# A change to a kernel

A Trainium2 kernel in raw Bass. Each change is traced through the code before it is run; then its result is given, and at the end why.

## The inputs

From the reference program:

~~~python
D_MODEL = 1024
BATCH = 1
SEQ = 512
DEPTH = 1
HEAD_DIM = 64
ATTN_HEADS = 8
ATTN_WIDTH = ATTN_HEADS * HEAD_DIM
ROPE_DIM = HEAD_DIM // 4
ROPE_THETA = 500000.0
DILATED_PATTERNS = ((128, 1), (512, 4), (2048, 16))
HG_HEADS = 4
HG_EXPAND = 128
HG_VDIM = 128
HG_KDIM = HG_HEADS * HG_EXPAND
HG_WIDTH = HG_HEADS * HG_VDIM
HG_CHUNK = 64
MIX_WIDTH = ATTN_WIDTH + HG_WIDTH
IN_SIZES = (ATTN_WIDTH, ATTN_WIDTH, ATTN_WIDTH, HG_KDIM, HG_KDIM, HG_WIDTH, HG_WIDTH)
IN_COLS = sum(IN_SIZES)
D_FF = 2816
EPS = 1e-6
NEG_INF = -1e30
DEPTH_2 = 2
N_HEADS = 8
N_KV = 2
HPG = N_HEADS // N_KV
ATTN_W = N_HEADS * HEAD_DIM
KV_W = N_KV * HEAD_DIM
CONV_CH = D_MODEL - ATTN_W
CONV_W = 3
D_MIX = ATTN_W + CONV_CH
CMP_BLOCK = 32
CMP_STRIDE = 16
CMP_HIDDEN = 256
SEL_BLOCK = 64
SEL_TOPN = 16
WINDOW = 512
WIN_QBLOCK = 128
SEL_QCHUNK = 64
N_EXPERTS = 8
TOP_K = 2
D_FF_EXPERT = 1408
N_DENSE = (DEPTH_2 + 1) // 2
N_MOE = DEPTH_2 // 2
ALPHA = (2 * DEPTH_2) ** 0.25
LN_EPS = 1e-5
def setup_inputs(seed=0):
    out = dict(first_inputs(seed))
    for name, value in second_inputs(seed + 1).items():
        if name != "x":
            out[name + "_2"] = value
    return out
def setup_inputs(seed=0):
    import zlib
    import numpy as np
    out = dict(_drawn_inputs(seed))
    spreads = {}
    factors = {'ffn1_norm': 3.188,
     'q_norm': 8.0,
     'k_norm': 8.0,
     'hg_out_norm': 4.497,
     'ffn2_norm': 5.525,
     'cmp_pos_2': 5.023,
     'cmp_b1_2': 8.0,
     'cmp_b2_2': 8.0}
    for name, (base, spread) in spreads.items():
        noise = np.random.default_rng([zlib.crc32(name.encode()), seed]).standard_normal(out[name].shape)
        drawn = base * np.exp(spread * noise) if base else spread * noise
        out[name] = jnp.asarray(drawn.astype(out[name].dtype))
    for name, factor in factors.items():
        out[name] = (out[name] * factor).astype(out[name].dtype)
    return out
~~~

## The kernel

This version passes the check below. Parts that the changes do not touch are left out, as marked.

~~~python
from contextlib import ExitStack
import numpy as np
import concourse.bass as bass
from concourse import mybir
F32 = mybir.dt.float32
F32R = mybir.dt.float32r
I32 = mybir.dt.int32
U32 = mybir.dt.uint32
ALU = mybir.AluOpType
ACT = mybir.ActivationFunctionType
AX = mybir.AxisListType
P = 128
S = 512
NT = S // P
D = 1024
KD = D // P
FF = 2816 // P
FF_PARTS = (12, 10)
HD = 64
HEADS = 8
SCALE = float(HD) ** -0.5
# ... lines 22 to 29 left out
NE = 8
FE = 1408 // P
CAP = 160
WIDE = 256
TAIL = CAP - P
# ... lines 35 to 44 left out
UPS = 12
NI = UPS + 6
RAWS, SPLITS = 6, 3
# ... lines 48 to 54 left out
    at, col = 0, {}
# ... lines 56 to 94 left out
def build(nc, t, out, stop="all"):
    sizes, first = stream_plan(stop)
    full = stop == "all"
    with ExitStack() as ctx:
# ... lines 99 to 120 left out
        with ExitStack() as mid:
# ... lines 122 to 147 left out
            with ExitStack() as mid2:
# ... lines 149 to 161 left out
                vcz = sb("vcz", [P, 2, 4, HD], on=mid2)
# ... lines 163 to 171 left out
        with ExitStack() as moe:
            gg_hi = sb("gg_hi", [P, FE, P], F32R, on=moe)
            gg_lo = sb("gg_lo", [P, FE, P], F32R, on=moe)
            hm = sb("hm", [P, FE, P], on=moe)
            xtok = sb("xtok", [P, NT, D], on=moe)
            raw_m = sb("raw_m", [P, RAWS, 2 * D], on=moe)
            wmh = sb("wmh", [P, SPLITS, 2 * D], F32R, on=moe)
            wml = sb("wml", [P, SPLITS, 2 * D], F32R, on=moe)
            lastrow = sb("lastrow", [P, 2 * D], on=moe)
            xrow = sb("xrow", [P, D], on=moe)
            xrow_t = sb("xrow_t", [TAIL, D], on=moe)
            xg_hi = sb("xg_hi", [P, KD, P], F32R, on=moe)
            xg_lo = sb("xg_lo", [P, KD, P], F32R, on=moe)
            xg_tail = sb("xg_tail", [P, KD, TAIL], on=moe)
            sil = sb("sil", [P, 2, 256], on=moe)
            sil_tail = sb("sil_tail", [P, 2, HD], on=moe)
            hm_tail = sb("hm_tail", [P, 3, P], on=moe)
            gg_tail = sb("gg_tail", [P, 3, P], on=moe)
            y_rows = sb("y_rows", [P, D], on=moe)
# ... lines 191 to 212 left out
        ps = ctx.enter_context(nc.psum_tensor("ps", [P, 8, S], F32))
# ... lines 214 to 242 left out
        split_base, at = {}, 0
# ... lines 244 to 283 left out
        def spread(c, g, i):
            return slice(g * HD, g * HD + HD), 4 + 2 * (c % 2), slice(i * P, (i + 1) * P), slice(0, (i + 1) * P)
        def recurrent(buf, h):
            return buf[:, h // 2, ITEM + (h % 2) * S:ITEM + (h % 2 + 1) * S]
        def pe_block1_mixer(pe):
# ... lines 289 to 412 left out
            def product(d):
# ... lines 414 to 422 left out
                for j in range(i + 2):
                    tiles = 2 if j <= i else 1
                    for g in range(2):
                        h = 2 * c + g
                        mm = nc.tensor.matmul(ps[g * HD:(g + 1) * HD, 6 + c % 2, (i + 2 - tiles) * P:(i + 2) * P],
                                              vtok[:, h // 4, j, (h % 4) * HD:(h % 4 + 1) * HD],
# ... lines 429 to 768 left out
        def pe_mixer(pe, l):
# ... lines 770 to 811 left out
            for g in range(2):
                for hh in range(2):
                    mm = nc.tensor.matmul(ps[0:NCMP, KEYS + 1, g * HD:(g + 1) * HD], hid[:, 1, hh, g * NCMP:(g + 1) * NCMP],
# ... lines 815 to 818 left out
            for i in range(NT):
                for c in range(4):
                    for part, src in enumerate((qh, ql)):
                        for g in range(2):
                            rows, at = slice(g * HD, g * HD + HD), (i % 2) * 256 + c * 2 * NPAD
# ... lines 824 to 826 left out
            def scores(s):
# ... lines 828 to 833 left out
                for product in range(3):
                    for g in range(2):
                        rows = slice(g * HD, g * HD + HD)
# ... lines 837 to 860 left out
            def product(d):
# ... lines 862 to 868 left out
                for j in range(i + 1):
                    for g in range(2):
                        mm = nc.tensor.matmul(ps[g * HD:(g + 1) * HD, 6 + t % 2, c * P:(c + 2) * P],
                                              vgate[:, j, 128 * b + g * HD:128 * b + (g + 1) * HD],
# ... lines 873 to 875 left out
                if d % 4 == 3:
                    pe.wait_ge(c_copied, t0 + t + 1)
                    for c in range(4):
                        for g in range(2):
                            mm = nc.tensor.matmul(ps[g * HD:(g + 1) * HD, 6 + t % 2, c * P:(c + 1) * P], vcz[:, g, c],
# ... lines 881 to 980 left out
        def dve_mixer(dve, chain, l):
# ... lines 982 to 985 left out
            for j in range(4):
                n = na + j
                ahead(dve_split, n, n % 2, n // 2, ITEM, j, 4)
                if j == 0:
# ... lines 990 to 992 left out
                    for kv in range(2):
# ... lines 994 to 996 left out
                        for g in range(2):
                            src = ps[g * HD:(g + 1) * HD, 4 * (n % 2) + kv].rearrange("p (m c r) -> p c m r", c=8, r=2)
                            for par in range(2):
                                rows = slice(par * HD, par * HD + HD)
                                for ch in range(2):
                                    ins = nc.vector.tensor_tensor(
                                        wnf[rows, 8 * ch:8 * ch + 8, g], src[:, :, ch:ch + NCMP, par],
                                        pos[rows, kv, 8 * ch:8 * ch + 8].unsqueeze(2).to_broadcast([HD, 8, NCMP]), ALU.add)
# ... lines 1005 to 1007 left out
                        if kv:
                            dve.sem_inc(evac_done, 1)
# ... lines 1010 to 1023 left out
            for j in range(4):
# ... lines 1025 to 1027 left out
                if j % 2 == 0:
                    dve.sem_inc(evac_done, 1)
# ... lines 1030 to 1039 left out
                dve.sem_inc(d_hidden, 1)
# ... lines 1041 to 1058 left out
            def conv_out(q):
# ... lines 1060 to 1067 left out
                dve.sem_inc(v_conv, 1)
            half_split(nb + 1, 0)
            dve.wait_ge(d_small, l + 1)
            for g in range(2):
                rows = slice(g * HD, g * HD + HD)
                nc.vector.tensor_scalar(kcf[rows, 0:NCMP], ps[rows, KEYS, g * NCMP:(g + 1) * NCMP], vec(f"cmp_b2k{l}")[rows], None,
                                        ALU.add).then_inc(d_chain, 1)
                for c in range(4):
                    ins = nc.vector.tensor_tensor(vcz[c * 32:c * 32 + NCMP, g, c], ps[0:NCMP, KEYS + 1, g * HD:(g + 1) * HD], b2v,
# ... lines 1077 to 1165 left out
            return cs[:, g].rearrange("p i c n -> p (i c n)")
        m_turned, m_rows, m_logits, m_logits_out, m_folded, m_pair, m_pair_exp, m_picked, m_ranks, m_list = (sem(n) for n in (
            "m_turned", "m_rows", "m_logits", "m_logits_out", "m_folded", "m_pair", "m_pair_exp", "m_picked", "m_ranks", "m_list"))
        tables3, rows_stored = sem("tables3"), sem("rows_stored")
        e_raw = [sem(f"e_raw{i}") for i in range(RAWS)]
        e_hi, e_lo, e_done, e_pick, e_index, e_gidx, e_gather, e_xturn, e_xhi, e_xlo, e_xtail = (sem(n) for n in (
            "e_hi", "e_lo", "e_done", "e_pick", "e_index", "e_gidx", "e_gather", "e_xturn", "e_xhi", "e_xlo", "e_xtail"))
        e_silu, e_glu, e_turn, e_ghi, e_gtail, e_glo, e_next, e_sidx, e_y_act, e_y_dve, e_scatter, e_stored = (sem(n) for n in (
            "e_silu", "e_glu", "e_turn", "e_ghi", "e_gtail", "e_glo", "e_next", "e_sidx", "e_y_act", "e_y_dve", "e_scatter", "e_stored"))
        e_cols, e_empty, e_wide, e_ready = sem("e_cols"), sem("e_empty"), sem("e_wide"), sem("e_ready")
        lastrow_loaded = sem("lastrow_loaded")
        y_loaded = [sem(f"y_loaded{i}") for i in range(NT)]
        f_stat, f_rstd, f_row = sem("f_stat"), sem("f_rstd"), sem("f_row")
        NP_AT = PLAN - 1
        at = 0
        tab = {}
        for name, width in MTAB:
            tab[name] = mtab[:, at:at + width]
            at += width
        iota, upper, ones, iota8, fold = (tab[n] for n in ("iota", "upper", "ones", "iota8", "fold"))
        router = tab["router"].rearrange("p (k e) -> p k e", e=32)
        rows_dram = nc.dram_tensor("token_rows", [S, D], F32, kind="Internal").ap()
        y_dram = nc.dram_tensor("expert_rows", [2 * S + CAP + 8, D], F32, kind="Internal").ap()
        y_quarters = y_dram.rearrange("r (g c) -> (r g) c", g=4)
        def up_size(grp):
            return 256 if grp < 4 else 192
        def ways(j):
            return 4 if j < 2 else 3
        def moe_size(n):
            n %= NI
            return 8 * up_size(n // 2) if n < UPS else D * min(2, FE - 2 * (n - UPS))
        def sp_moe(sp):
            def load(expert, n):
                src = t["moe"][bass.ds(expert * NI + n, 1) if not isinstance(expert, int) else slice(expert * NI + n, expert * NI + n + 1)]
                sp.dma_start(raw_m[:, n % RAWS, 0:moe_size(n)],
                             src.rearrange("o p c -> (o p) c")[:, 0:moe_size(n)]).then_inc(e_raw[n % RAWS], 16)
            sp.wait_ge(evac_done, len(sizes))
            for n in range(RAWS):
                load(0, n)
            sp.dma_start(lastrow[:], t["lastrow"].to_broadcast([P, 2 * D])).then_inc(lastrow_loaded, 16)
            for tt in range(NT):
                sp.wait_ge(m_rows, 2 * tt + 2)
                sp.dma_start(rows_dram[tt * P:(tt + 1) * P], xtok[:, tt]).then_inc(rows_stored, 16)
            for n in range(RAWS, NI):
                sp.wait_ge(e_done, n - RAWS + 1)
                load(0, n)
            sp.wait_ge(m_list, 1)
            passes = sp.value_load(plan[0:1, 0, NP_AT:NP_AT + 1], min_val=NE, max_val=NE + EXTRA)
            with sp.Fori(0, passes - 1) as q:
                expert = sp.value_load(plan[0:1, 1, bass.ds(q + 1, 1)], min_val=0, max_val=NE - 1)
                for n in range(NI):
                    sp.wait_ge(e_done, q * NI + (NI + n - RAWS + 1))
                    load(expert, n)
            last = sp.value_load(plan[0:1, 1, NP_AT:NP_AT + 1], min_val=NE - 1, max_val=NE + EXTRA - 1)
            for n in range(2):
                sp.wait_ge(e_done, last * NI + (NI + n - RAWS + 1))
                sp.sem_inc(e_raw[n], 16)
            sp.wait_ge(e_scatter, passes * 32)
            for tt in range(NT):
                for c in range(2):
                    sp.dma_start(raw_m[:, 2 + tt, c * D:(c + 1) * D],
                                 y_dram[c * S + tt * P:c * S + (tt + 1) * P]).then_inc(y_loaded[tt], 16)
            for tt in range(NT):
                sp.wait_ge(f_row, tt + 1)
                sp.dma_start(out[tt * P:(tt + 1) * P], xtok[:, tt]).then_inc(stored, 16)
            sp.wait_ge(stored, 16 * NT)
        def pool_moe(pool):
            pool.wait_ge(n_bias, KD)
            pool.dma_start(mtab[:], t["mtab"]).then_inc(tables3, 16)
            def gather():
                pool.indirect_dma_start(xrow[:], None, rows_dram, bass.IndirectOffsetOnAxis(ap=gidx[:, 0:1], axis=0)).then_inc(e_gather, 16)
                pool.indirect_dma_start(xrow_t[:], None, rows_dram,
                                        bass.IndirectOffsetOnAxis(ap=gidx[0:TAIL, 1:2], axis=0)).then_inc(e_gather, 16)
            pool.wait_ge(e_gidx, 1)
            pool.wait_ge(rows_stored, 16 * NT)
            gather()
            pool.wait_ge(m_list, 1)
            passes = pool.value_load(plan[0:1, 0, NP_AT:NP_AT + 1], min_val=NE, max_val=NE + EXTRA)
            with pool.Fori(0, passes) as p:
                pool.wait_ge(e_gidx, p + 2)
                pool.wait_ge(e_xturn, p * 2 + 2)
                pool.sem_inc(e_ready, 1)
                gather()
                pool.wait_ge(e_y_act, p + 1)
                pool.wait_ge(e_y_dve, p + 1)
                pool.wait_ge(e_sidx, p + 1)
                pool.sem_inc(e_ready, 1)
                pool.indirect_dma_start(y_dram, bass.IndirectOffsetOnAxis(ap=sidx[:, 0:1], axis=0), y_rows[:], None).then_inc(e_scatter, 16)
                pool.indirect_dma_start(y_quarters, bass.IndirectOffsetOnAxis(ap=sidx[:, 1:2], axis=0), y_tail[:], None).then_inc(e_scatter, 16)
                pool.wait_ge(e_scatter, p * 32 + 32)
                pool.sem_inc(e_stored, 1)
        def pe_moe(pe):
            pe.wait_ge(tables3, 16)
            for k in range(KD):
                g = k % 4
                pe.wait_ge(n_bias, k + 1)
                mm = nc.tensor.matmul(ps[32 * g:32 * g + 32, 4], router[:, k], xT[:, k], start=(k < 4), stop=(k >= 4))
            mm.then_inc(m_logits, 1)
            def turn_rows(b):
                tt, kh = b // 2, b % 2
                if b >= 4:
                    pe.wait_ge(m_rows, b - 3)
                for kk in range(4):
                    mm = nc.tensor.transpose(ps[:, b % 4, kk * P:(kk + 1) * P], xT[:, 4 * kh + kk, tt * P:(tt + 1) * P], ident)
                mm.then_inc(m_turned, 1)
            for b in range(4):
                turn_rows(b)
            pe.wait_ge(m_logits_out, 1)
            for tt in range(NT):
                mm = nc.tensor.matmul(ps[:, 5, tt * NE:(tt + 1) * NE], logits_t[:, tt * P:(tt + 1) * P], fold, start=True, stop=True)
            mm.then_inc(m_folded, 1)
            for b in range(4, 8):
                turn_rows(b)
            pe.wait_ge(m_picked, 1)
            for tt in range(NT + 1):
                for s in range(tt + 1 if tt < NT else NT):
                    mm = nc.tensor.matmul(ps[:, 6, tt * NE:(tt + 1) * NE], upper if s == tt else ones, picked[:, s],
                                          start=(s == 0), stop=(s == min(tt, NT - 1)))
            mm.then_inc(m_ranks, 1)
            def index(p):
                pe.wait_ge(e_pick, p + 1)
                if not isinstance(p, int):
                    pe.wait_ge(e_gtail, p * 3 - 2)
                for part in range(2):
                    for tt in range(NT):
                        mm = nc.tensor.matmul(ps[:, 5, P + 4 * part:P + 4 * part + 4], pick[:, tt, part * P:(part + 1) * P],
                                              pcol[:, tt], start=(tt == 0), stop=(tt == NT - 1))
                mm.then_inc(e_index, 1)
            def turn_x(p, part):
                pe.wait_ge(e_gather, p * 32 + 32)
                for k in range(4):
                    mm = nc.tensor.transpose(ps[:, part, k * P:(k + 1) * P],
                                             xrow[:, (4 * part + k) * P:(4 * part + k + 1) * P], ident)
                if part:
                    for k in range(KD):
                        mm = nc.tensor.transpose(ps[:, 2, k * TAIL:(k + 1) * TAIL], xrow_t[:, k * P:(k + 1) * P],
                                                 ident[0:TAIL, 0:TAIL])
                mm.then_inc(e_xturn, 1)
            index(0)
            turn_x(0, 0)
            turn_x(0, 1)
# ... lines 1307 to 1330 stand in the diff
                    for k in range(4):
                        kk = 4 * half + k
                        cols = slice(2 * w * k, 2 * w * (k + 1))
                        dst = ps[:, grp % 2, 0:2 * w]
# ... lines 1335 to 1343 stand in the diff
                        pe.wait_ge(e_next, p + 2)
                    for g in range(ways(j)):
# ... lines 1346 to 1395 stand in the diff
                act.wait_ge(m_turned, b + 1)
                nc.scalar.copy(xtok[:, tt, kh * S:(kh + 1) * S], ps[:, b % 4]).then_inc(m_rows, 1)
            act.wait_ge(m_pair, 1)
            nc.scalar.activation(pair[:, 0], pair[:, 0], ACT.Exp).then_inc(m_pair_exp, 1)
            def split(p, n, ahead=0):
                act.wait_ge(e_raw[n % RAWS], ((p + ahead) * (NI // RAWS) + (n // RAWS + 1)) * 16)
                if not (isinstance(p, int) and n < SPLITS):
                    act.wait_ge(e_done, (p + ahead) * NI + (n - SPLITS + 1))
                cols = slice(0, moe_size(n))
                nc.scalar.copy(wmh[:, n % SPLITS, cols], raw_m[:, n % RAWS, cols]).then_inc(e_hi, 1)
            def x_hi_part(p, part):
                act.wait_ge(e_xturn, p * 2 + (part + 1))
                dst = xg_hi[:, 4 * part:4 * part + 4].rearrange("p k c -> p (k c)")
                nc.scalar.copy(dst, ps[:, part]).then_inc(e_xhi, 1)
                if part:
                    nc.scalar.copy(xg_tail.rearrange("p k c -> p (k c)"), ps[:, 2, 0:KD * TAIL]).then_inc(e_xtail, 1)
            split(0, 0)
            split(0, 1)
            x_hi_part(0, 0)
            x_hi_part(0, 1)
            act.wait_ge(m_list, 1)
            passes = act.value_load(plan[0:1, 0, NP_AT:NP_AT + 1], min_val=NE, max_val=NE + EXTRA)
            with act.Fori(0, passes) as p:
                def silu(grp):
                    w, rows = up_size(grp), 32 * ways(grp // 2)
                    act.wait_ge(e_done, p * NI + (2 * grp + 2))
                    nc.scalar.activation(sil[:, grp % 2, 0:w], ps[:, grp % 2, 0:w], ACT.Silu)
                    nc.scalar.activation(sil_tail[0:rows, grp % 2], ps[0:rows, 2 + grp % 2, 0:HD],
                                         ACT.Silu).then_inc(e_silu, 1)
                def hidden(j):
                    act.wait_ge(e_turn, p * 3 + (j + 1))
                    n = ways(j)
                    nc.scalar.copy(gg_hi[:, 4 * j:4 * j + n].rearrange("p k c -> p (k c)"), ps[:, 4, 0:n * P]).then_inc(e_ghi, 1)
                    nc.scalar.copy(gg_tail[:, j, 0:32 * n], ps[:, 5, 0:32 * n]).then_inc(e_gtail, 1)
                for n in range(NI):
                    if n % 2 == 0 and 2 <= n <= UPS:
                        silu(n // 2 - 1)
                    if n in (6, 10, 14):
                        hidden((n - 6) // 4)
                    if n == 14:
                        x_hi_part(p + 1, 0)
                    if n == 16:
                        x_hi_part(p + 1, 1)
                    if n + 2 < NI:
                        split(p, n + 2)
                    else:
                        split(p, n + 2 - NI, 1)
                act.wait_ge(e_done, p * NI + NI)
                act.wait_ge(e_sidx, p + 1)
                nc.scalar.activation(y_rows[:, 0:S], ps[:, 6], ACT.Copy, scale=cur[:, 0:1])
                nc.scalar.activation(y_tail[:], ps[:, 3, 0:256], ACT.Copy, scale=cur[:, 1:2]).then_inc(e_y_act, 1)
            act.preload_act_table_set(LN_EXP)
            for tt in range(NT):
                act.wait_ge(f_stat, tt + 1)
                chain.then(nc.scalar.activation(mv[:, tt, 2:3], mv[:, tt, 1:2], ACT.Ln, bias=LN_EPS))
                nc.scalar.activation(mv[:, tt, 3:4], mv[:, tt, 2:3], ACT.Exp, scale=-0.5).then_inc(f_rstd, 1)
        def dve_moe(dve, chain):
            dve.wait_ge(m_logits, 1)
            nc.vector.tensor_copy(logits_t[:], ps[:, 4]).then_inc(m_logits_out, 1)
            nc.vector.memset(pcol.rearrange("p t (a b) -> p t a b", b=2)[:, :, 1, 1:2], 1.0)
            nc.vector.tensor_copy(pcol[:, :, 1], tab["ids"])
            dve.wait_ge(m_folded, 1)
            chain.then(nc.vector.tensor_copy(rt[:, 0], ps[:, 5, 0:NT * NE]))
            lg, top = (rt[:, i].rearrange("p (t e) -> p t e", e=NE) for i in (0, 1))
            for tt in range(NT):
                ins = nc.vector.max(top[:, tt], lg[:, tt])
            chain.then(ins)
            for tt in range(NT):
                ins = nc.vector.max_index(top_at[:, tt], top[:, tt], lg[:, tt])
            chain.then(ins)
            chain.then(nc.vector.tensor_copy(rt[:, 2], top_at.rearrange("p t e -> p (t e)")))
            at = rt[:, 2].rearrange("p (t e) -> p t e", e=NE)
            nc.vector.tensor_tensor(pair[:, 0], top[:, :, 1], top[:, :, 0], ALU.subtract).then_inc(m_pair, 1)
            wide = [P, NT, NE]
            iota_b = iota8.unsqueeze(1).to_broadcast(wide)
            is1, is2 = (rt[:, i].rearrange("p (t e) -> p t e", e=NE) for i in (3, 4))
            nc.vector.tensor_tensor(is1, iota_b, at[:, :, 0:1].to_broadcast(wide), ALU.is_equal)
            chain.then(nc.vector.tensor_tensor(is2, iota_b, at[:, :, 1:2].to_broadcast(wide), ALU.is_equal))
            nc.vector.tensor_tensor(picked[:], is1, is2, ALU.add).then_inc(m_picked, 1)
            dve.wait_ge(m_pair_exp, 1)
            chain.then(nc.vector.tensor_scalar(pair[:, 1], pair[:, 0], 1.0, None, ALU.add))
            chain.then(nc.vector.reciprocal(pair[:, 2], pair[:, 1]))
            chain.then(nc.vector.tensor_tensor(pair[:, 3], pair[:, 0], pair[:, 2], ALU.mult))
            by_token = tables[:, :, :, 1].rearrange("p e t -> p t e")
            nc.vector.scalar_tensor_tensor(by_token, is2, float(S), tab["ids"].unsqueeze(2).to_broadcast(wide), ALU.mult, ALU.add)
            chain.then(nc.vector.tensor_tensor(is1, is1, pair[:, 2].unsqueeze(2).to_broadcast(wide), ALU.mult))
            chain.then(nc.vector.tensor_tensor(is2, is2, pair[:, 3].unsqueeze(2).to_broadcast(wide), ALU.mult))
            chain.then(nc.vector.tensor_tensor(tables[:, :, :, 0].rearrange("p e t -> p t e"), is1, is2, ALU.add))
            dve.wait_ge(m_ranks, 1)
            chain.then(nc.vector.scalar_tensor_tensor(rt[:, 5], ps[:, 6, 0:NT * NE], 1.0,
                                                      picked.rearrange("p t e -> p (t e)"), ALU.add, ALU.mult))
            for r in range(BLOCKS):
                ins = nc.vector.tensor_scalar(ranks[:, r * NE:(r + 1) * NE].rearrange("p e t -> p t e"),
                                              rt[:, 5].rearrange("p (t e) -> p t e", e=NE), -1.0 - r * CAP, None, ALU.add)
            chain.then(ins)
            def choose(p, row, expert):
                nc.vector.tensor_copy(pcol.rearrange("p t (a b) -> p t a b", b=2)[:, :, :, 0],
                                      tables[:, expert].rearrange("p o t a -> p (o t) a"))
                nc.vector.tensor_copy(rank_col[:], ranks[:, row].rearrange("p o t -> p (o t)")).then_inc(e_cols, 1)
                dve.wait_ge(e_cols, p + 1)
                for tt in range(NT):
# ... lines 1497 to 1527 left out
            def split(p, n, ahead=0):
                dve.wait_ge(e_hi, (p + ahead) * NI + (n + 1))
                cols = slice(0, moe_size(n))
                nc.vector.tensor_tensor(wml[:, n % SPLITS, cols], raw_m[:, n % RAWS, cols], wmh[:, n % SPLITS, cols].bitcast(F32),
# ... lines 1532 to 1539 left out
            dve.sem_inc(e_stored, 1)
            dve.sem_inc(e_glo, 1)
# ... lines 1542 to 1545 left out
            with dve.Fori(0, passes) as p:
                def glu(grp):
                    w, j, b = up_size(grp), grp // 2, grp % 2
                    ng = ways(j)
                    dve.wait_ge(e_silu, p * 6 + (grp + 1))
                    nc.vector.tensor_tensor(hm[:, 4 * j:4 * j + ng, HD * b:HD * (b + 1)],
                                            sil[:, b, 0:w].rearrange("p (g c) -> p g c", g=ng),
                                            ps[:, b, w:2 * w].rearrange("p (g c) -> p g c", g=ng), ALU.mult)
                    nc.vector.tensor_tensor(hm_tail[0:32 * ng, j, HD * b:HD * (b + 1)], sil_tail[0:32 * ng, b],
                                            ps[0:32 * ng, 2 + b, HD:P], ALU.mult).then_inc(e_glu, 1)
                def hidden(j):
                    dve.wait_ge(e_ghi, p * 3 + (j + 1))
                    n = ways(j)
                    cols = slice(4 * j, 4 * j + n)
                    nc.vector.tensor_tensor(gg_lo[:, cols].rearrange("p k c -> p (k c)"), ps[:, 4, 0:n * P],
                                            gg_hi[:, cols].rearrange("p k c -> p (k c)").bitcast(F32), ALU.subtract).then_inc(e_glo, 1)
# ... lines 1562 to 1568 left out
                for n in range(NI):
                    if n % 2 == 0 and 2 <= n <= UPS:
# ... lines 1571 to 1577 left out
                    if n + 2 < NI:
                        split(p, n + 2)
                    else:
                        split(p, n + 2 - NI, 1)
# ... lines 1582 to 1591 left out
                dve.wait_ge(e_done, p * NI + NI)
                nc.vector.tensor_scalar(y_rows[:, S:D], ps[:, 7], cur[:, 0:1], None, ALU.mult).then_inc(e_y_dve, 1)
            def finish(tt):
                dve.wait_ge(f_rstd, tt + 1)
                chain.then(nc.vector.scalar_tensor_tensor(xtok[:, tt], xtok[:, tt], mv[:, tt, 0:1], lastrow[:, 0:D],
                                                          ALU.subtract, ALU.mult))
                nc.vector.scalar_tensor_tensor(xtok[:, tt], xtok[:, tt], mv[:, tt, 3:4], lastrow[:, D:2 * D],
                                               ALU.mult, ALU.add).then_inc(f_row, 1)
            dve.wait_ge(lastrow_loaded, 16)
            for tt in range(NT):
                dve.wait_ge(y_loaded[tt], 32)
                chain.then(nc.vector.scalar_tensor_tensor(xtok[:, tt], xtok[:, tt], ALPHA, raw_m[:, 2 + tt, 0:D], ALU.mult, ALU.add))
                chain.then(nc.vector.tensor_tensor(xtok[:, tt], xtok[:, tt], raw_m[:, 2 + tt, D:2 * D], ALU.add))
# ... lines 1605 to 1703 left out
        def _(act):
# ... lines 1705 to 1745 left out
            def ffn(name, ups, after=None):
                for part, count in enumerate(FF_PARTS):
                    n0 = first[f"{name}_up{part}"]
                    u0 = ups + (FF_PARTS[0] if part else 0)
                    def up(n, slot, half, j):
                        ahead(act_split, n, slot, half, ITEM, j, count)
                        if name in RMS:
                            if isinstance(j, int) and j == 0 and part == 0:
                                rms_rstd(name)
                            act.wait_ge(u_ready, j + (u0 + 1))
                            src = scaled[:, slot, 0]
                        else:
                            act.wait_ge(item_done, n + 1)
                            src = ps[:, 4 * slot]
                        nc.scalar.activation(silu_t[:, slot], src, ACT.Silu).then_inc(silu_ready, 1)
                        if name in RMS:
                            act.wait_ge(gated_ready, j + (u0 + 1))
                        else:
                            act.wait_ge(evac_done, n + 1)
                        dst = ah[:, j] if isinstance(j, int) else ah[:, bass.ds(j, 1)].rearrange("p o s -> p (o s)")
                        nc.scalar.copy(dst, gated[:, slot]).then_inc(hidden_hi, 1)
                    item_loop(act, n0, count, up, peel_last=True, peel_first=part == 0)
                    size = 2 * count * TILE
                    def down(n, slot, half, j):
                        ahead(act_split, n, slot, half, size, j, 4)
                        if part and after:
                            act.wait_ge(evac_done, n + 1)
                            for c in (2 * j, 2 * j + 1):
                                rms_hi(after, c)
                                rms_square(after, c)
                    if part and after:
                        for j in range(4):
                            n = first[f"{name}_down{part}"] + j
                            down(n, n % 2, n // 2, j)
                    else:
                        item_loop(act, first[f"{name}_down{part}"], 4, down, peel_last=True)
# ... lines 1782 to 1834 left out
        def _(dve):
# ... lines 1836 to 1858 left out
            def ffn(name, ups, old, new, after=None):
                for part, count in enumerate(FF_PARTS):
                    n0 = first[f"{name}_up{part}"]
                    u0 = ups + (FF_PARTS[0] if part else 0)
                    def up(n, slot, half, j):
                        ahead(dve_split, n, slot, half, ITEM, j, count)
                        u = j + u0
                        if name in RMS:
                            if isinstance(j, int) and j == 0 and part == 0:
                                dve.wait_ge(r_rstd, RMS[name] + 1)
                            dve.wait_ge(item_done, n + 1)
                            nc.vector.tensor_tensor(scaled[:, slot, 0], ps[:, 4 * slot], rstd[:], ALU.mult).then_inc(u_ready, 1)
                            nc.vector.tensor_tensor(scaled[:, slot, 1], ps[:, 4 * slot + 1], rstd[:], ALU.mult).then_inc(evac_done, 1)
                            dve.wait_ge(silu_ready, u + 1)
                            dve.wait_ge(evac_done, n + 1)
                            nc.vector.tensor_tensor(gated[:, slot], silu_t[:, slot], scaled[:, slot, 1],
                                                    ALU.mult).then_inc(gated_ready, 1)
                            dve.wait_ge(gated_ready, u + 1)
                        else:
                            dve.wait_ge(silu_ready, u + 1)
                            if not (isinstance(u, int) and u < 2):
                                dve.wait_ge(hidden_lo, u - 1)
                            nc.vector.tensor_tensor(gated[:, slot], silu_t[:, slot], ps[:, 4 * slot + 1],
                                                    ALU.mult).then_inc(evac_done, 1)
                        dve.wait_ge(hidden_hi, u + 1)
                        if isinstance(j, int):
                            hi, lo = ah[:, j], al[:, j]
                        else:
                            hi, lo = (a[:, bass.ds(j, 1)].rearrange("p o s -> p (o s)") for a in (ah, al))
                        nc.vector.tensor_tensor(lo, gated[:, slot], hi.bitcast(F32),
                                                ALU.subtract).then_inc(hidden_lo, 1)
                    item_loop(dve, n0, count, up, peel_last=True, peel_first=part == 0)
                    size = 2 * count * TILE
                    def down(n, slot, half, j):
                        ahead(dve_split, n, slot, half, size, j, 4)
                        add_to_x(n, slot, j, old if part == 0 else 1.0, new)
                        if part and after:
                            dve.wait_ge(evac_done, n + 1)
                            for c in (2 * j, 2 * j + 1):
                                rms_lo(after, c)
                    if part and after:
                        for j in range(4):
                            n = first[f"{name}_down{part}"] + j
                            down(n, n % 2, n // 2, j)
                    else:
                        item_loop(dve, first[f"{name}_down{part}"], 4, down, peel_last=True)
# ... lines 1905 to 1974 left out
        def _(pe):
# ... lines 1976 to 1997 left out
            def columns(stage, count, chunks, hi_x, lo_x, ready, base, order=None, rms=None):
                order = order or range(chunks)
                def step(n, slot, half, j):
# ... lines 2001 to 2003 left out
                    for i, k in enumerate(order) if eager else ():
# ... lines 2005 to 2007 left out
                        for m in range(2):
                            tile = slice((m * chunks + k) * TILE, (m * chunks + k + 1) * TILE)
                            mm = split_product(ps[:, 4 * slot + m], wh[:, slot, tile], wl[:, slot, tile],
                                               hi_x[:, k], lo_x[:, k], i, chunks - 1)
                    for m in range(2) if not eager else ():
                        for k in range(chunks):
                            tile = slice((m * chunks + k) * TILE, (m * chunks + k + 1) * TILE)
                            mm = split_product(ps[:, 4 * slot + m], wh[:, slot, tile], wl[:, slot, tile],
                                               hi_x[:, k], lo_x[:, k], k, chunks - 1)
# ... lines 2017 to 2099 left out
def expert_layout(wg, wu, wd):
    w = np.zeros((NE, NI, P, 2 * D), np.float32)
    starts = [0, 256, 512, 768, 1024, 1216, 1408]
    for grp in range(6):
        cols = slice(starts[grp], starts[grp + 1])
        both = np.concatenate([wg[:, :, cols], wu[:, :, cols]], axis=2)
        width = both.shape[2]
        both = both.reshape(NE, 2, 4, P, width).transpose(0, 1, 3, 2, 4)
        w[:, 2 * grp:2 * grp + 2, :, 0:4 * width] = both.reshape(NE, 2, P, 4 * width)
    order = [[starts[2 * j + b] + HD * g + c for b in range(2) for c in range(HD)] for j in range(3) for g in range(4 if j < 2 else 3)]
    rows = wd[:, np.array(order).reshape(-1)].reshape(NE, FE, P, D)
    for c in range(FE):
        w[:, UPS + c // 2, :, (c % 2) * D:(c % 2 + 1) * D] = rows[:, c]
    return w.reshape(NE * NI, P, 2 * D)
def shape_constants():
# ... lines 2115 to 2118 left out
    consts[:, ONES_D:ONES_D + P] = 1.0 / D
    consts[:, ONES_H:ONES_H + P] = (p // HD == q // HD) / HD
    half = HD // 8
    d = q % HD
# ... lines 2123 to 2136 left out
    for h in range(2):
        for i in range(half):
            rope[h * HD + i, 0], rope[h * HD + half + i, 0] = cos[i], cos[i]
            rope[h * HD + i, 1], rope[h * HD + half + i, 1] = -sin[i], sin[i]
# ... lines 2141 to 2147 left out
def lay_out(i, stop):
    def cols(w):
        return w.reshape(-1, P).T
    x = np.asarray(i["x"]).reshape(S, D)
# ... lines 2152 to 2155 left out
        at, n = VCOL[name]
# ... lines 2157 to 2183 left out
    for l in range(2 if stop == "all" else 1):
# ... lines 2185 to 2191 left out
        pairs = np.arange(HEADS * HD).reshape(2, 4, HD).transpose(1, 0, 2).reshape(-1)
        u, bg, cg = (w[:, 1304 + 512 * n:1816 + 512 * n] for n in range(3))
        ucg = np.concatenate([u.reshape(D, 4, 1, P), cg.reshape(D, 4, 1, P)], axis=2).reshape(D, D)
# ... lines 2195 to 2201 left out
        w2 = i["cmp_w2_2"][l].reshape(2, 2, P, HD).transpose(0, 2, 1, 3)
# ... lines 2203 to 2222 left out
    t["lastrow"] = np.stack([i["ln2_g_2"][1], i["ln2_b_2"][1]]).reshape(1, 2 * D)
    t["moe"] = expert_layout(i["moe_wg_2"][0], i["moe_wu_2"][0], i["moe_wd_2"][0])
    return t
def kernel(**inputs):
# ... lines 2227 to 2231 left out
    shape = (S, D) if STOP == "all" else (P, KD, S)
# ... lines 2233 to 2235 left out
    return got.reshape(1, S, D) if STOP == "all" else got
STOP = "all"
~~~

## The check

Each version is built for the chip and then run in the instruction-level simulator with its race detector on. The run must end, and the outputs must be finite and agree with the reference within bounds. A version can fail by a data race, a semaphore race, a deadlock, NaN or inf, wrong values, a read of memory that it has not written, or a refusal by the build. The simulator fills memory that was never written with NaN and refuses most reads of bytes that still belong to an earlier tile.

## Change 1, to the kernel above

~~~diff
--- before.py
+++ after.py
@@ -1307,24 +1307,26 @@
             pe.wait_ge(m_list, 1)
             passes = pe.value_load(plan[0:1, 0, NP_AT:NP_AT + 1], min_val=NE, max_val=NE + EXTRA)
             with pe.Fori(0, passes) as p:
-                def up(n):
+                def loaded(n):
+                    pe.wait_ge(e_raw[n % RAWS], p * (16 * NI // RAWS) + (16 * (n // RAWS) + 16))
+                def up_tail(n):
                     grp, half = n // 2, n % 2
                     w, j = up_size(grp), grp // 2
-                    def tail():
-                        if n == 0:
-                            pe.wait_ge(e_xtail, p + 1)
-                        pe.wait_ge(e_hi, p * NI + (n + 1))
-                        if half == 0 and grp >= 2:
-                            pe.wait_ge(e_glu, p * 6 + (grp - 1))
-                        for k in range(4):
-                            both = raw_m[:, n % RAWS, 2 * w * k:2 * w * (k + 1)].rearrange("p (b c) -> p b c", b=2)
-                            for g in range(ways(j)):
-                                mm = nc.tensor.matmul(ps[32 * g:32 * g + 32, 2 + grp % 2, 0:P], xg_tail[:, 4 * half + k],
-                                                      both[:, :, HD * g:HD * (g + 1)], start=(half == 0 and k == 0),
-                                                      stop=(half == 1 and k == 3))
-                        return mm
-                    if half:
-                        tail()
+                    if n == 0:
+                        pe.wait_ge(e_xtail, p + 1)
+                    loaded(n)
+                    if half == 0 and grp >= 2:
+                        pe.wait_ge(e_glu, p * 6 + (grp - 1))
+                    for k in range(4):
+                        both = raw_m[:, n % RAWS, 2 * w * k:2 * w * (k + 1)].rearrange("p (b c) -> p b c", b=2)
+                        for g in range(ways(j)):
+                            mm = nc.tensor.matmul(ps[32 * g:32 * g + 32, 2 + grp % 2, 0:P], xg_tail[:, 4 * half + k],
+                                                  both[:, :, HD * g:HD * (g + 1)], start=(half == 0 and k == 0),
+                                                  stop=(half == 1 and k == 3))
+                    return mm
+                def up_full(n):
+                    grp, half = n // 2, n % 2
+                    w = up_size(grp)
                     if n == 0:
                         pe.wait_ge(e_xlo, p * 2 + 2)
                     pe.wait_ge(e_lo, p * NI + (n + 1))
@@ -1335,9 +1337,7 @@
                         nc.tensor.matmul(dst, xg_hi[:, kk], wmh[:, n % SPLITS, cols], start=(kk == 0), stop=False)
                         nc.tensor.matmul(dst, xg_hi[:, kk], wml[:, n % SPLITS, cols], start=False, stop=False)
                         mm = nc.tensor.matmul(dst, xg_lo[:, kk], wmh[:, n % SPLITS, cols], start=False, stop=(kk == KD - 1))
-                    if not half:
-                        mm = tail()
-                    mm.then_inc(e_done, 1)
+                    return mm
                 def turn_hidden(j):
                     pe.wait_ge(e_glu, p * 6 + (2 * j + 2))
                     if j == 1:
@@ -1346,50 +1346,60 @@
                         nc.tensor.transpose(ps[:, 4, g * P:(g + 1) * P], hm[:, 4 * j + g], ident)
                     rows = 32 * ways(j)
                     nc.tensor.transpose(ps[:, 5, 0:rows], hm_tail[0:rows, j], ident[0:rows, 0:rows]).then_inc(e_turn, 1)
-                def down(n):
-                    first_c = 2 * (n - UPS)
-                    chunks = range(first_c, min(first_c + 2, FE))
-                    def tail():
-                        pe.wait_ge(e_hi, p * NI + (n + 1))
-                        pe.wait_ge(e_gtail, p * 3 + (first_c // 4 + 1))
-                        if n == UPS:
-                            pe.wait_ge(e_glu, p * 6 + 6)
-                        for c in chunks:
-                            for g in range(4):
-                                at = (c - first_c) * D + g * 256
-                                mm = nc.tensor.matmul(ps[32 * g:32 * g + 32, 3, 0:256],
-                                                      gg_tail[:, c // 4, TAIL * (c % 4):TAIL * (c % 4 + 1)],
-                                                      raw_m[:, n % RAWS, at:at + 256], start=(c == 0), stop=(c == FE - 1))
-                        return mm
-                    if n % 2:
-                        tail()
-                    pe.wait_ge(e_glo, p * 3 + (first_c // 4 + 2))
+                def chunks_of(n):
+                    return range(2 * (n - UPS), min(2 * (n - UPS) + 2, FE))
+                def down_tail(n):
+                    loaded(n)
+                    pe.wait_ge(e_gtail, p * 3 + (chunks_of(n)[0] // 4 + 1))
+                    if n == UPS:
+                        pe.wait_ge(e_glu, p * 6 + 6)
+                    for c in chunks_of(n):
+                        for g in range(4):
+                            at = (c - chunks_of(n)[0]) * D + g * 256
+                            mm = nc.tensor.matmul(ps[32 * g:32 * g + 32, 3, 0:256],
+                                                  gg_tail[:, c // 4, TAIL * (c % 4):TAIL * (c % 4 + 1)],
+                                                  raw_m[:, n % RAWS, at:at + 256], start=(c == 0), stop=(c == FE - 1))
+                    return mm
+                def down_full(n):
+                    pe.wait_ge(e_glo, p * 3 + (chunks_of(n)[0] // 4 + 2))
                     pe.wait_ge(e_lo, p * NI + (n + 1))
-                    for c in chunks:
+                    for c in chunks_of(n):
                         for half in range(2):
-                            at = (c - first_c) * D + half * S
+                            at = (c - chunks_of(n)[0]) * D + half * S
                             cols = slice(at, at + S)
                             dst = ps[:, 6 + half]
                             nc.tensor.matmul(dst, gg_hi[:, c], wmh[:, n % SPLITS, cols], start=(c == 0), stop=False)
                             nc.tensor.matmul(dst, gg_hi[:, c], wml[:, n % SPLITS, cols], start=False, stop=False)
                             mm = nc.tensor.matmul(dst, gg_lo[:, c], wmh[:, n % SPLITS, cols], start=False, stop=(c == FE - 1))
-                    if n % 2 == 0:
-                        mm = tail()
-                    mm.then_inc(e_done, 1)
-                for n in range(UPS):
-                    up(n)
-                    if n in (5, 9):
+                    return mm
+                for n in range(0, UPS, 4):
+                    up_full(n)
+                    up_full(n + 1)
+                    if n:
                         turn_hidden(n // 4 - 1)
-                    if n == 7:
+                    up_tail(n).then_inc(e_done, 1)
+                    up_tail(n + 1).then_inc(e_done, 1)
+                    up_tail(n + 2)
+                    up_tail(n + 3)
+                    up_full(n + 2).then_inc(e_done, 1)
+                    up_full(n + 3).then_inc(e_done, 1)
+                    if n == 4:
                         index(p + 1)
-                for n in range(UPS, NI):
-                    down(n)
-                    if n == UPS + 1:
-                        turn_hidden(2)
-                    if n == UPS + 1:
-                        turn_x(p + 1, 0)
-                    if n == UPS + 3:
-                        turn_x(p + 1, 1)
+                down_full(UPS)
+                down_full(UPS + 1)
+                turn_hidden(2)
+                turn_x(p + 1, 0)
+                down_tail(UPS).then_inc(e_done, 1)
+                down_tail(UPS + 1).then_inc(e_done, 1)
+                down_tail(UPS + 2)
+                down_tail(UPS + 3)
+                down_full(UPS + 2).then_inc(e_done, 1)
+                down_full(UPS + 3).then_inc(e_done, 1)
+                turn_x(p + 1, 1)
+                down_full(UPS + 4)
+                down_tail(UPS + 4).then_inc(e_done, 1)
+                down_tail(UPS + 5)
+                down_full(UPS + 5).then_inc(e_done, 1)
         def act_moe(act, chain):
             for b in range(8):
                 tt, kh = b // 2, b % 2
~~~

### Trace

1. The diff in order.
   - `loaded(n)` is new: a PE wait on `e_raw[n % RAWS]`.
   - `up_tail(n)` replaces the nested `tail()`. Its `e_hi` wait is gone and `loaded(n)` stands in its place. It reads `raw_m` and `xg_tail` and writes PSUM bank `2 + grp % 2`.
   - `up_full(n)` keeps its waits `e_xlo` and `e_lo` and writes bank `grp % 2`. The `e_done` increment moves to the caller.
   - `down_tail` swaps `e_hi` for `loaded`; it reads `gg_tail` and `raw_m` and writes bank 3. `down_full` writes banks 6 and 7.
   - The schedule is regrouped in fours, and `turn_hidden` and `turn_x(p + 1, 0)` move.

2. Count in `loaded`. NI = 18, RAWS = 6, so each slot gets 3 loads per pass: `16 * NI // RAWS` = 48. For p=0, n=0 the value is 16; n=7 gives 32; n=17 gives 48; p=1, n=2 gives 64. ACT's `split` waits on `(p*3 + n//6 + 1) * 16`, the same numbers. The next load into a slot is issued only after `e_done` counts the item, so no other load's engine increments can fill the count. The full multiple of 16 is awaited, as the Trainium skill's DMA page requires. The formula holds.

3. Is an `e_done` increment early anywhere? n=0,1: fulls first, increment on the tails. n=2,3: tails first, increment on the fulls. Items 12 to 17 follow the same shape, with 16 and 17 separately. Each increment, in order 1 to 18, follows both halves of its item, and matmuls complete in program order by the TensorE page. So the reuse of `raw_m` by SP (`e_done >= n-5`) and of `wmh` by ACT (`e_done >= n-2`) is covered.

4. Could the late increments deadlock? `up_full(1)` needs split(1), done ahead. `up_full(3)` needs split(3), which needs `e_done` 1, and 2 is present. `up_full(5)` needs split(5), `e_done` 3, with 4 present; ACT reaches it after `silu(0)`, needing 2. `turn_hidden(0)` at n=4 needs `e_glu` 2, hence `silu(1)`, hence `e_done` 4: present. `up_full(9)` needs 7 with 8 present. `down_full(13)` needs split(13), `e_done` 11, with 12 present. `down_full(15)` needs 13 with 14 present. `down_full(17)` needs 15 with 17 present. Raw loads for `down_tail(15)` need `e_done` 10, with 14 present. `hidden(0)` at ACT n=6 follows `silu(2)`, needing `e_done` 6, which arrives with `up_tail(5)`. No cycle shows.

5. `turn_hidden` and its banks 4 and 5. Does `turn_hidden(1)` overwrite what `hidden(0)` still reads? It follows `up_full(9)`, whose `e_lo` wait of 10 comes from DVE split(9), at DVE n=7; that split waits on `e_hi` 10 from ACT n=7, behind both ACT copies of `hidden(0)`. The exact line of the DVE `hidden` call is left out; only `e_glo` can be traced. `turn_hidden(2)` follows `down_full(13)`, similarly placed behind `e_lo` 14. This place shows no failure.

6. Up tails inside one pass. `up_tail(4)` waits on `e_glu` 1, so bank 2 is free of grp 0's readers. `up_tail(6)` waits on `e_glu` 2, needing `e_done` 4, with 6 present, and bank 3 is then free of grp 1. `up_tail(8)` waits on 3, `up_tail(10)` on 4. `down_tail(12)` waits on `e_glu` 6 before it takes bank 3. These hold.

7. Across passes: who reads banks 2 and 3 last in pass p? Bank 2 is read by the `xg_tail` copy, `ps[:, 2, 0:KD * TAIL]`, closed by `e_xtail`, which `up_tail(0)` awaits. Bank 3 holds the tail output of the down products, read after the item loop:
   `act.wait_ge(e_done, p * NI + NI)` and then `nc.scalar.activation(y_tail[:], ps[:, 3, 0:256], ACT.Copy, scale=cur[:, 1:2]).then_inc(e_y_act, 1)`.
   The first write to bank 3 in pass p+1 is `up_tail(2)`: grp = 1, bank 2 + 1 = 3, columns 0:128, `start=True` at k=0.

8. What holds `up_tail(2)` of pass p+1 behind that ACT read? Before the change, `up(2)` ran its full part first, with `e_lo` at least (p+1)*18 + 3, and `tail()` waited on `e_hi` (p+1)*18 + 3. That `e_hi` increment is split(p+1, 2), issued by ACT at n=0 of its iteration p+1, after the `y_tail` activation. The removed wait, and the full part standing ahead of it, carried the ordering.

9. After the change, PE passes these waits from the end of pass p to `up_tail(2)` with p=1 as the new pass:
   - `up_full(0)`: `e_xlo` 4 and `e_lo` 19. split(1, 0) is made ahead, at n=16 of pass 0.
   - `up_full(1)`: `e_lo` 20, from split(1, 1) at n=17 of pass 0, before ACT's `y_tail`.
   - `up_tail(0)`: `e_xtail` 2, from `x_hi_part` at ACT n=16 of pass 0, also before; `e_raw[0]` 64.
   - `up_tail(1)`: `e_raw[1]` 64.
   - `up_tail(2)`: `loaded(2)` on `e_raw[2]` 64. SP issues that load after `e_done` 0*18 + (18 + 2 - 6 + 1) = 15. No `e_glu` wait, since `grp >= 2` is false.

10. Could one of these reach `e_y_act` indirectly? `e_xlo` is a DVE product, whose increment lines are left out; DVE's visible gates there are `e_silu`, `e_ghi` and `e_hi`, with `e_done` only at the end of the pass. `e_y_act` is awaited in the printed lines only by Pool, which then increments `e_scatter` and `e_stored`. PE's `turn_x(p+1, ...)` waits only on the gather, issued before Pool's `e_y_act` wait. No printed path carries the `y_tail` read to PE.

11. So a PE write of bank 3, partitions 0 to 127, and an ACT read of the same bank and columns stand unordered at each turn of the pass loop. ACT also waits on `e_sidx` before that read. The PSUM page calls this a bank × quadrant collision when simultaneous, and `start=True` would overwrite the result if the read were later. With at least NE = 8 passes, the pair occurs seven times or more. Banks 6 and 7, read at the same point, are next written much later, behind `e_lo` of item 12, and remain ordered.

12. Weighing: counters, slots and deadlock order hold. The lost `e_hi` wait leaves `up_tail(2)` free to write bank 3 against the previous pass's `y_tail` read. With 24 full matmuls in between, the values may well come out right, but a detector that follows semaphore ordering should flag the pair. A data race is the forecast.

Verdict before the run: it fails with a data race (chance of passing: 10 in 100).

### Result

The version failed with a data race.

~~~text
PsumBankConflict: PSUM bank conflict (core 0): PE WRITE(ps) and the earlier Activation READ(ps) both use PSUM bank 3, partitions 0-31, and nothing orders them: the earlier instruction is Activation instruction #941 and engine PE is only synchronized with Activation instructions through #939.
Prior Instruction I-3450 : ACT Activation out=[dt.float32@y_tail_set:[[256, 128], [1, 256]]] in=[dt.float32@ps_set+1536:[[4096, 128], [1, 256]], 0, dt.float32@cur_set+1:[[2, 128], [1, 1]], 0] func=ActivationFunctionType.Copy  update:S[e_y_act]++1
Current Instruction I-14809 :  PE Matmult wait:S[e_raw2]>=R[PE_tmp_14772] out=[dt.float32@ps_set+1536:[[4096, 32], [1, 128]]] in=[dt.float32@raw_m_set+4096:[[12288, 128], [256, 2], [1, 64]], dt.float32@xg_tail_set:[[256, 128], [1, 32]]] start_tensor_calc=True stop_tensor_calc=False tile_size=(128, 32) tile_position=(0, 0) 
~~~

## Trying a fix

Steps 7 to 11 found this fault: the matmul waiting on `e_raw2` is `up_tail(2)`, whose first bank 3 write meets the `y_tail` Activation #941, while PE is synchronized only through #939. A repair can make PE wait for the previous pass's `e_y_act` increment.

~~~diff
--- before.py
+++ after.py
@@ -1315,4 +1315,6 @@
                     if n == 0:
                         pe.wait_ge(e_xtail, p + 1)
+                    if n == 2:
+                        pe.wait_ge(e_y_act, p)
                     loaded(n)
                     if half == 0 and grp >= 2:
~~~

After p completed passes `e_y_act` stands at p, so the wait covers the last `y_tail` read and passes at once when p is 0. ACT needs only the previous pass's `e_done` counts and `e_sidx` there, so no printed cycle arises. The next increment follows this pass's `e_done` increments, so it cannot race the wait. Banks 6 and 7 stay behind `e_lo`. The remaining risk is an ordering in left-out DVE lines that this fault hid. Chance of passing: 86 in 100.

The patched version passed the check.

The run confirms that the race is gone and that the wait causes no deadlock in the check; the patched version was not run on a chip. The wait names the reading activation's own increment, so it cures the fault, and the overlap of `up_tail(2)` and `up_tail(3)` with the `y_tail` read is given up. An `e_hi` wait for item 2 at the same place would order it too, but would also wait for that split.

## Why change 1 failed

The deciding rule comes from the message and from the Trainium skill's page "PSUM — Partial Sum Buffer": two engines on one bank × quadrant need ordering. Before the change, the old `up(2)` was held by waits on its own item's split, which ACT issues only in its next iteration, after the `y_tail` read. `loaded(2)` follows SP's loads and carries no such order. On a chip, a simultaneous access raises `PSUM_COLLISION`, and a late read takes overwritten sums; the code bounds neither delay.

The trace in hindsight. Steps 8 to 11 decided it and hold: the result bears out that none of the recounted waits carries the `y_tail` read to PE.

Steps 5 and 10 leaned on left-out DVE lines, for the `hidden` calls and `e_xlo`. For step 10 the result settles the doubt: no unprinted path ordered the pair. For step 5, the patched version keeps the same `turn_hidden` placement, and the check accepted it.

To carry over. When work on a PSUM bank is hoisted ahead of another part or its wait is exchanged for a load count, check what the old waits also carried, in particular the previous loop pass's last read of that bank by another engine.
